# A change to a kernel

A Trainium2 kernel in raw Bass. Each change is traced through the code before it is run; then its result is given, and at the end why.

## The inputs

From the reference program:

~~~python
D_MODEL = 1024
BATCH = 1
SEQ = 512
DEPTH = 2
HEAD_DIM = 64
N_HEADS = D_MODEL // HEAD_DIM
N_MIXERS = 4
GROUP_HEADS = N_HEADS // N_MIXERS
GROUP_WIDTH = GROUP_HEADS * HEAD_DIM
D_FF = 4 * D_MODEL
NORM_EPS = 1e-6
Q_BLOCK = 128
NEG_INF = -1e30
FORCE = 1e30
TINY = 1e-30
N_BUCKETS = 32
MAX_DISTANCE = 128
N_BIAS_HEADS = 3 * GROUP_HEADS
MOBA_BLOCK = 256
MOBA_TOPK = 3
MOBA_Q_CHUNK = 64
NSA_KV_DIM = HEAD_DIM
CMP_LEN = 32
CMP_STRIDE = 16
CMP_HIDDEN = 256
SLC_LEN = 64
SLC_TOPN = 4
WINDOW = 512
DIFF_HALF = HEAD_DIM // 2
SPLIT_SIZES = ((GROUP_WIDTH,) * 3
               + (GROUP_WIDTH,) * 3
               + (GROUP_WIDTH,)
               + (NSA_KV_DIM,) * 6
               + (3 * GROUP_HEADS,)
               + (GROUP_WIDTH,) * 3)
D_IN = sum(SPLIT_SIZES)
D_FF_2 = 2816
D_POOL = 256
POOL_WINDOWS = (2, 4, 8, 16)
POOL_GROUP = D_POOL // len(POOL_WINDOWS)
D_CONV = 256
CONV_WIDTH = 3
NA_HEADS = 8
NA_HEAD_DIM = 64
D_NA = NA_HEADS * NA_HEAD_DIM
def setup_inputs(seed=0):
    out = dict(first_inputs(seed))
    for name, value in second_inputs(seed + 1).items():
        if name != "x":
            out[name + "_2"] = value
    return out
def setup_inputs(seed=0):
    import zlib
    import numpy as np
    out = dict(_drawn_inputs(seed))
    spreads = {}
    factors = {'cmp_pos_k': 23.094,
     'cmp_pos_v': 3.044,
     'diff_lambda': 15.2,
     'pool_scale_2': 3.249,
     'rpb_2': 64.0}
    for name, (base, spread) in spreads.items():
        noise = np.random.default_rng([zlib.crc32(name.encode()), seed]).standard_normal(out[name].shape)
        drawn = base * np.exp(spread * noise) if base else spread * noise
        out[name] = jnp.asarray(drawn.astype(out[name].dtype))
    for name, factor in factors.items():
        out[name] = (out[name] * factor).astype(out[name].dtype)
    return out
~~~

## The kernel

This version passes the check below. Parts that the changes do not touch are left out, as marked.

~~~python
import math
from contextlib import ExitStack
import numpy as np
import concourse.bass as bass
from concourse import mybir
ALU = mybir.AluOpType
ACT = mybir.ActivationFunctionType
AX = mybir.AxisListType
F32 = mybir.dt.float32
F32R = mybir.dt.float32r
P = 128
DEPTH = 2
SEQ = 512
D_MODEL = 1024
NT = SEQ // P
NC = D_MODEL // P
HEAD = 64
# ... lines 18 to 27 left out
CMP_LEN, CMP_STRIDE, CMP_HIDDEN = 32, 16, 256
N_CMP = (SEQ - CMP_LEN) // CMP_STRIDE + 1
CMP_PAD = 32
SLC_LEN, SLC_TOPN = 64, 4
N_SLC = SEQ // SLC_LEN
# ... lines 33 to 36 left out
GRID_H = SEQ // GRID_W
NA_HEADS, NA_PAIRS = 8, 4
# ... lines 39 to 56 left out
R_ATT, R_CMP, R_OUT = 2, 2, NC // SLOTS
R_UP, R_DOWN = PART // SLOTS, NC // SLOTS
# ... lines 59 to 71 left out
GP_SETUP = NC // 2
GP_OUT = 3 * R_ATT * 2
GP_MLP = GP_OUT + NC // 2
GP_PART1 = (PART + NC) // 2
GPS1 = GP_MLP + PARTS1 * GP_PART1
GP_FFN = sum(PARTS2) + len(PARTS2) * NC // 2
GP_PROJ = GP_FFN
GP_NA = GP_PROJ + 2
GP_OUT2 = GP_NA + 2 * NA_PAIRS
GP_FFN2 = GP_OUT2 + NC // 2
GPS2 = GP_FFN2 + GP_FFN
GP_B2 = GP_SETUP + DEPTH * GPS1
SPLITS1, SPLITS2 = 3, 4
SPLIT_B2 = DEPTH * SPLITS1 + 1
(ST_NORM, ST_SB, ST_MB, ST_DF, ST_NSA, ST_NSP, ST_OUT, ST_NORM2, ST_MLP) = (0, 1, 3, 5, 7, 8, 10, 11, 12)
STAGES1 = 13
ST_FINAL = 1 + DEPTH * STAGES1
ST_B2 = ST_FINAL + 1
(ST_FFN1, ST_LN0, ST_PROJ, ST_NA, ST_POOL, ST_OUT2, ST_LN1, ST_FFN2, ST_LN2) = (0, 1, 2, 3, 7, 8, 9, 10, 11)
# ... lines 91 to 107 left out
CONST, CONST_W = columns(ident=P, ones=P, head_ones=P, strict=SEQ, cover=N_SLC, past=NT * N_SLC,
# ... lines 109 to 113 left out
def emit(nc, x_in, weights, const_in, bucket_in, par1_in, par2_in, table_in, rpb_in, out):
    with ExitStack() as ctx:
        def sb(name, shape, dtype=F32):
            return ctx.enter_context(nc.sbuf_tensor(name, shape, dtype))
        def sem(name):
            return ctx.enter_context(nc.semaphore(name))
        bias_scratch = nc.dram_tensor("bias_scratch", (12, P, SEQ + P), F32, kind="Internal").ap()
        xT = sb("xT", [P, NC, SEQ])
        mixT = sb("mixT", [P, NC, SEQ])
# ... lines 123 to 138 left out
        rows = sb("rows", [P, 2, SEQ])
# ... lines 140 to 146 left out
        ident, ones = c("ident"), c("ones")
        space = big[:, :].rearrange("p (f s) -> p f s", s=SEQ)
# ... lines 149 to 184 left out
                    (sel_bias[:, 0, :], sel_bias[:, 1, :]), (flat2(vs_nat), flat2(vw_nat))]
        t5_nsa = side[:, 4:8, :]
        bucket = score[:, :, :].rearrange("p b s -> p (b s)")[0:N_BUCKETS + 1, 0:SEQ + P]
        vec = prob[:, :, :].rearrange("p b s -> p (b s)")[0:12, 0:SEQ + P]
# ... lines 189 to 194 stand in the diff
            assert place2[0] <= 1024
            return small[:, place2[0] - n:place2[0]]
        negmax, denom, recip = bit(STATS), bit(STATS), bit(STATS)
        lam2, lam_one, lam_scale, lam_eps, lam_tmp, subln = bit(2), bit(1), bit(1), bit(1), bit(2), bit(1)
# ... lines 199 to 220 left out
        scp = [bank("score0"), bank("score1")]
        trp = [bank("trans0"), bank("trans1")]
        outp, spare = bank("outp"), bank("spare")
        w_loaded = [sem(f"w_loaded{s}") for s in range(SLOTS)]
        pieces_done = sem("pieces_done")
        evacuated = [sem("evacuated0"), sem("evacuated1")]
        const_loaded, x_loaded, table_loaded = sem("const_loaded"), sem("x_loaded"), sem("table_loaded")
        par_loaded, rpb_loaded = sem("par_loaded"), sem("rpb_loaded")
        split_done = sem("split_done")
        op_raw, op_hi, op_lo, op_lo_pool = sem("op_raw"), sem("op_hi"), sem("op_lo"), sem("op_lo_pool")
        hid_ready, relu_ready = sem("hid_ready"), sem("relu_ready")
        bias_stored, t5_loaded, stored = sem("bias_stored"), sem("t5_loaded"), sem("stored")
# ... lines 233 to 239 stand in the diff
        qk_ready, v_ready = sem("qk_ready"), sem("v_ready")
        v_turned, v_copied = sem("v_turned"), sem("v_copied")
        pair_ready = sem("pair_ready")
        bias_ready = sem("bias_ready")
        scores_ready, biased, exped, normed = sem("scores_ready"), sem("biased"), sem("exped"), sem("normed")
        sel_ready = sem("sel_ready")
        transposed, pt_ready, pv_done = sem("transposed"), sem("pt_ready"), sem("pv_done")
        sb_scores, sb_z, sb_log, sb_arg, sb_prob = (sem("sb_scores"), sem("sb_z"), sem("sb_log"), sem("sb_arg"),
                                                    sem("sb_prob"))
        df_weight, df_sq, df_sum, df_rstd = (sem("df_weight"), sem("df_sq"),
                                                        sem("df_sum"), sem("df_rstd"))
        hid_out, hid_turned, low_cleared = sem("hid_out"), sem("hid_turned"), sem("low_cleared")
        ns_turned, ns_copied, blocks_ready, hid_copied, hid_sq, hid_poly, hid_exp, gelu_ready = (
            sem("ns_turned"), sem("ns_copied"), sem("blocks_ready"), sem("hid_copied"), sem("hid_sq"),
            sem("hid_poly"), sem("hid_exp"), sem("gelu_ready"))
        cmp_kv, cmp_copied, cmp_scores, cmp_shift, cmp_exp, pc_ready, pc_turned, pc_copied, imp_ready = (
            sem("cmp_kv"), sem("cmp_copied"), sem("cmp_scores"), sem("cmp_shift"), sem("cmp_exp"),
            sem("pc_ready"), sem("pc_turned"), sem("pc_copied"), sem("imp_ready"))
        gate_exp = sem("gate_exp")
        silu_ready = sem("silu_ready")
        pooled, pool_mm, pool_done = sem("pooled"), sem("pool_mm"), sem("pool_done")
        out_turned, out_copied = sem("out_turned"), sem("out_copied")
# ... lines 262 to 264 left out
        def settle(eng, *waits):
            waits = [(s, eng.compute_val(value)) for s, value in waits]
            eng.wait_ge(const_loaded, 16)
            for s, value in waits:
                eng.wait_ge(s, value)
        def begin(eng, stage):
            settle(eng, *[(end, stage) for end in (pe_end, act_end, dve_end, pool_end)])
        def finish(eng, end):
            eng.drain().then_inc(end, 1)
        @block.sync
        def _(sp):
            sp.dma_start(const[:, :], const_in).then_inc(const_loaded, 16)
            sp.dma_start(space[:, 0:2 * NT, :].rearrange("p (t h) s -> p t (h s)", t=NT),
# ... lines 278 to 307 left out
        def _(pe):
            def product(slot, rnd, accum, n=NC, hi=opH, lo=opL, ready=None):
                pe.wait_ge(split_done, rnd * SLOTS + slot + 1)
                for k in range(n):
                    if ready is not None:
                        pe.wait_ge(*ready(k))
# ... lines 314 to 316 left out
                    mm = pe.matmul(accum[:, :], wL[:, slot, w], hi[:, k, :], start=False, stop=k == n - 1)
                mm.then_inc(pieces_done, 1)
            def group(j, rnd, gp, n=NC, hi=opH, lo=opL, ready=None):
                pe.wait_ge(evacuated[j % 2], gp + j // 2)
                product(j, rnd, acc[j % 2], n, hi, lo, ready)
            def four(rnd, gp, n=NC, hi=opH, lo=opL, ready=None):
                for j in range(SLOTS):
                    group(j, rnd, gp, n, hi, lo, ready if j == 0 else None)
            def down(rounds, gps, hids, n):
                for r in range(R_DOWN):
                    four(r + rounds, r * 2 + gps, n, hidH, hidL,
                         (lambda k: (hid_ready, hids + k + 1)) if r == 0 else None)
# ... lines 329 to 343 stand in the diff
                mm.then_inc(ln_var, 1)
                finish(pe, pe_end)
            def project(it, rnd, gp, ready=None):
                group(0, rnd, gp, ready=ready)
                group(1, rnd, gp)
                pe.wait_ge(qk_ready, it + 1)
                def rest():
                    pe.wait_ge(v_ready, it + 1)
                    for t in range(NT):
                        mm = pe.transpose(spare[:, t * P:(t + 1) * P], vT[:, t * P:(t + 1) * P], ident)
                    mm.then_inc(v_turned, 1)
                    group(3, rnd, gp)
                    pe.wait_ge(v_copied, it + 1)
                return {1: lambda: group(2, rnd, gp), 2: rest}
            def turn_probs(m, width, tb):
                if m >= 2:
                    pe.wait_ge(pt_ready, tb + m - 1)
                for j in range(width // P):
                    mm = pe.transpose(trp[m % 2][:, j * P:(j + 1) * P], m_prob[0][:, j * P:(j + 1) * P], ident)
                mm.then_inc(transposed, 1)
            m_prob = [None]
            def apply_values(m, tb, hh, t, width, values, first=True, last=True, extra=None):
# ... lines 366 to 370 left out
                for j in range(n):
                    mm = pe.matmul(o, values(j), probT[:, m % 2, j * P:(j + 1) * P],
                                   start=first and extra is None and j == 0, stop=last and j == n - 1)
                mm.then_inc(pv_done, 1)
            def softmax_maps(mb, nb, tb, maps, after={}):
                n = len(maps)
                for i in range(n + 3):
                    if i < n:
# ... lines 379 to 381 left out
                        pe.matmul(scp[i % 2][:, 0:width], q, k, start=True, stop=True).then_inc(scores_ready, 1)
# ... lines 383 to 397 left out
            def stick_breaking(layer, pair):
                it = layer * 6 + pair
                after = project(it, layer * ROUNDS1 + pair + ROUND_SB, layer * GPS1 + pair * 2 + GP_SETUP,
                                op_ready(layer * SPLITS1))
                ub, tb = layer * (2 * U) + pair * U, layer * TRS1 + pair * U + TR_SB
                units = [(hh, t) for hh in range(2) for t in range(NT)]
                for i, (hh, t) in enumerate(units):
                    if i >= 2:
                        pe.wait_ge(sb_z, ub + i - 1)
                    pe.matmul(scp[i % 2][:, 0:(t + 1) * P], q_tile(hh, t), half_of(kT, hh)[:, 0:(t + 1) * P],
# ... lines 408 to 421 left out
            def moba(layer, pair):
                it = layer * 6 + pair + 2
                after = project(it, layer * ROUNDS1 + pair + ROUND_MB,
                                layer * GPS1 + pair * 2 + (GP_SETUP + 2 * R_ATT))
# ... lines 426 to 430 left out
            def differential(layer, pair):
                it = layer * 6 + pair + 4
                after = project(it, layer * ROUNDS1 + pair + ROUND_DF,
                                layer * GPS1 + pair * 2 + (GP_SETUP + 4 * R_ATT))
# ... lines 435 to 438 left out
                for i in range(U + 3):
                    if i < U:
                        hh, t = units[i]
                        for half in range(2):
# ... lines 443 to 446 left out
                            pe.matmul(scp[half][:, 0:(t + 1) * P], qT[at:at + DIFF_HALF, t * P:(t + 1) * P],
# ... lines 448 to 461 left out
            def nsa_select(layer):
                rnd = layer * ROUNDS1 + ROUND_CMP
                for i, to in ((1, acc[0]), (2, acc[1]), (3, spare)):
                    for t in range(NT):
                        mm = pe.transpose(to[:, t * P:(t + 1) * P], side[:, i, t * P:(t + 1) * P], ident)
                    mm.then_inc(ns_turned, 1)
# ... lines 468 to 470 left out
                for n in range(R_CMP * SLOTS):
                    s = n % SLOTS
                    pe.wait_ge(split_done, (rnd + n // SLOTS) * SLOTS + s + 1)
                    for k in range(per):
# ... lines 475 to 477 left out
                        to = scp[0][:, 0:CMP_HIDDEN]
                        pe.matmul(to, flatH[:, b], wH[:, s, w], start=l == 0, stop=False)
                        pe.matmul(to, flatH[:, b], wL[:, s, w], start=False, stop=False)
                        mm = pe.matmul(to, flatL[:, b], wH[:, s, w], start=False, stop=l == CMP_LEN - 1)
                    mm.then_inc(pieces_done, 1)
                settle(pe, (hid_out, layer + 1))
                for h in range(2):
                    mm = pe.transpose(scp[1][:, h * HEAD:(h + 1) * HEAD], rows[0:HEAD, 1, h * P:(h + 1) * P],
                                      ident[0:HEAD, 0:HEAD])
                mm.then_inc(hid_turned, 1)
                pe.wait_ge(gelu_ready, layer * 2 + 2)
                for half in range(2):
                    for h in range(2):
                        pe.matmul(half_of(scp[0], half)[:, 0:N_CMP], p1("w2k")[:, h * HEAD:(h + 1) * HEAD],
                                  gx[:, h, 0:N_CMP], start=h == 0, stop=h == 1)
                for h in range(2):
                    mm = pe.matmul(scp[1][:, 0:HEAD], h1v[:, h, :, :].rearrange("p a b -> p (a b)"),
                                   p1("w2v")[:, h * HEAD:(h + 1) * HEAD], start=h == 0, stop=h == 1)
                mm.then_inc(cmp_kv, 1)
                pe.wait_ge(cmp_copied, layer + 1)
                for t in range(NT):
                    for h in range(HEADS):
                        at = (t * PAIRS + h // 2) * CMP_PAD
                        mm = pe.matmul(trp[h % 2][:, at:at + N_CMP],
                                       half_of(side[:, 4 + h // 2, :], h % 2)[:, t * P:(t + 1) * P],
                                       half_of(kcT, h % 2)[:, 0:N_CMP], start=True, stop=True)
                mm.then_inc(cmp_scores, 1)
                for n, src, to in ((0, pc, trp[1]), (1, pcg, trp[0])):
                    pe.wait_ge(pc_ready, layer * 2 + n + 1)
                    for t in range(NT):
                        mm = pe.transpose(to[:, t * P:(t + 1) * P], src[:, t, :, :].rearrange("p a b -> p (a b)"),
                                          ident)
                    mm.then_inc(pc_turned, 1)
                    if n == 0:
                        pe.wait_ge(pc_copied, layer * 2 + 1)
                        for t in range(NT):
                            mm = pe.matmul(scp[0][:, t * N_SLC:(t + 1) * N_SLC], pcT[:, t * P:(t + 1) * P],
                                           c("cover"), start=True, stop=True)
                        mm.then_inc(imp_ready, 1)
# ... lines 517 to 532 left out
            def neighbourhood(layer, pair):
                it = layer * NA_PAIRS + pair + DEPTH * 6
                after = project(it, layer * ROUNDS2 + pair + (ROUND_B2 + ROUND_NA),
                                layer * GPS2 + pair * 2 + (GP_B2 + GP_NA))
# ... lines 537 to 542 left out
            def ffn(split, rounds, gps, hids):
                for part, (r_gu, n) in enumerate(zip(R_GU, PARTS2)):
                    with pe.Fori(0, r_gu) as r:
                        four(r + rounds, r * 2 + gps, ready=op_ready(split) if part == 0 else None)
                    down(rounds + r_gu, gps + n, hids, n)
                    rounds, gps, hids = rounds + r_gu + R_DOWN, gps + n + NC // 2, hids + n
# ... lines 549 to 551 left out
            for k in range(NC):
                if k >= 2:
                    pe.wait_ge(evacuated[k % 2], k // 2)
                for t in range(NT):
                    at = t * D_MODEL + k * P
                    mm = pe.transpose(acc[k % 2][:, t * P:(t + 1) * P], big[:, at:at + P], ident)
                mm.then_inc(x_turned, 1)
            pe.wait_ge(table_loaded, 32)
            pe.matmul(scp[0][0:12, 0:SEQ], tab33[:, :], bucket[:, 0:SEQ], start=True, stop=True)
            pe.matmul(scp[1][0:12, 0:P], tab33[:, :], bucket[:, SEQ:SEQ + P], start=True, stop=True
                      ).then_inc(vec_ready, 1)
# ... lines 563 to 569 stand in the diff
                with pe.Fori(0, PAIRS) as pair:
                    moba(layer, pair)
                with pe.Fori(0, PAIRS) as pair:
                    differential(layer, pair)
                begin(pe, stage + ST_NSA)
                nsa_select(layer)
                with pe.Fori(0, PAIRS) as pair:
                    begin(pe, stage + pair + ST_NSP)
                    nsa_pair(layer, pair)
                with pe.Fori(0, R_OUT) as r:
# ... lines 580 to 586 stand in the diff
                    gps = layer * GPS1 + part * GP_PART1 + (GP_SETUP + GP_MLP)
                    with pe.Fori(0, R_UP) as r:
# ... lines 589 to 602 stand in the diff
                with pe.Fori(0, NA_PAIRS) as pair:
                    neighbourhood(layer, pair)
                begin(pe, stage + ST_POOL)
                for i in range(2):
                    settle(pe, (pooled, layer * 2 + i + 1))
                    for g in range(2):
                        mm = pe.matmul(half_of(scp[i], g)[:, :], half_of(p2("pool_w"), g)[:, i * HEAD:(i + 1) * HEAD],
                                       half_of(score[:, i, :], g), start=True, stop=True)
                    mm.then_inc(pool_mm, 1)
                finish(pe, pe_end)
                with pe.Fori(0, R_OUT) as r:
# ... lines 614 to 623 stand in the diff
                t, half = n // 2, n % 2
                if n >= 2:
                    pe.wait_ge(out_copied, n - 1)
                for k in range(NC // 2):
                    mm = pe.transpose(acc[n % 2][:, k * P:(k + 1) * P],
                                      xT[:, half * NC // 2 + k, t * P:(t + 1) * P], ident)
                mm.then_inc(out_turned, 1)
        @block.scalar
        def _(act):
            def copy(to, src, scale=1.0):
                return act.activation(to, src, ACT.Copy, scale=scale)
            def power(rs, src, scale, eps, n_ready):
                act.activation(rs, src, ACT.Ln, scale=scale, bias=eps)
                act.drain()
                act.activation(rs, rs, ACT.Exp, scale=-0.5).then_inc(n_ready, 1)
            def op_high(src, k, n=None):
                if n is not None:
# ... lines 641 to 648 stand in the diff
                for k in range(NC):
                    op_high(to, k, n)
                finish(act, act_end)
            def layer_norm(n):
                for k in range(NC):
                    act.wait_ge(centred, n * NC + k + 1)
                    act.activation(squares[:, k, :], xT[:, k, :], ACT.Square).then_inc(ln_squared, 1)
                act.wait_ge(ln_var, n + 1)
                power(rows[:, 0, :], scp[1][:, :], 1.0 / D_MODEL, eps_ln, ln_rstd)
            def shift(n, which):
                for k in range(NC):
                    act.wait_ge(ln_scaled, n * NC + k + 1)
                    act.activation(xT[:, k, :], xT[:, k, :], ACT.Identity,
                                   bias=p2("ln_b")[:, which * NC + k:which * NC + k + 1])
                    act.drain()
                    op_high(xT, k)
                finish(act, act_end)
            def project(done, scale, to_side, side_scale, it, by_column=False):
                def out_of(j, to, s, order=None):
                    settle(act, (pieces_done, done + j + 1))
                    src = acc[j % 2][:, :]
                    if by_column and order == "tiles":
                        src = src.rearrange("p (r t c) -> p r t c", r=GRID_H, t=NT)
                        to = to.rearrange("p (t r c) -> p r t c", r=GRID_H, t=NT)
                    elif by_column and order == "columns":
                        src = src.rearrange("p (r c) -> p r c", r=GRID_H)
                        to = to.rearrange("p (c r) -> p r c", r=GRID_H)
                    return copy(to, src, s).then_inc(evacuated[j % 2], 1)
# ... lines 677 to 693 left out
            def softmax_exp(m, width, mb, to):
                act.wait_ge(biased, mb + m + 1)
                act.activation(to[:, 0:width], score[:, m % 2, 0:width], ACT.Exp,
# ... lines 697 to 739 left out
            def differential(layer, pair):
# ... lines 741 to 756 left out
                act.activation(score[:, 0, :], outp[:, :], ACT.Square).then_inc(df_sq, 1)
# ... lines 758 to 760 left out
            def nsa_select(layer):
# ... lines 762 to 771 left out
                copy(rows[0:HEAD, 1, 0:CMP_HIDDEN], scp[0][0:HEAD, 0:CMP_HIDDEN]).then_inc(hid_out, 1)
# ... lines 773 to 777 left out
                act.activation(gt[:, :, 0:N_CMP], gx[:, :, 0:N_CMP], ACT.Square).then_inc(hid_sq, 1)
# ... lines 779 to 807 left out
            def ffn(stage, rounds, count):
                begin(act, stage)
                for r_gu, n in zip(R_GU, PARTS2):
                    with act.Fori(0, r_gu) as r:
                        for j in range(2):
                            settle(act, (pieces_done, r * SLOTS + rounds * SLOTS + 2 * j + 1),
                                   *[(evacuated[1], r * 2 + count)][j:])
                            act.activation(evac[:, j, :], acc[0][:, :], ACT.Silu).then_inc(evacuated[0], 1)
# ... lines 816 to 823 left out
            for k in range(0, NC, 2):
                act.wait_ge(x_turned, k + 1)
                copy(xT[:, k, :], acc[0][:, :]).then_inc(evacuated[0], 1)
# ... lines 827 to 829 left out
            act.drain().then_inc(vec_copied, 1)
            act.wait_ge(vec_copied, 1)
# ... lines 832 to 841 left out
            with act.Fori(0, DEPTH) as layer:
# ... lines 843 to 875 left out
                with act.Fori(0, PARTS1) as part:
                    done = layer * (ROUNDS1 * SLOTS) + part * (R_PART1 * SLOTS) + ROUND_MLP * SLOTS
                    tiles = layer * (PARTS1 * PART) + part * PART
                    for j in range(PART):
# ... lines 880 to 882 left out
                        settle(act, *waits)
                        act.activation(evac[:, j % 2, :], acc[j % 2][:, :], ACT.Relu).then_inc(evacuated[j % 2], 1)
                        act.drain()
                        act.activation(hidH[:, j, :], evac[:, j % 2, :], ACT.Square).then_inc(relu_ready, 1)
# ... lines 887 to 890 left out
            with act.Fori(0, DEPTH) as layer:
# ... lines 892 to 907 left out
                for j in range(SLOTS):
                    act.wait_ge(pieces_done, layer * (ROUNDS2 * SLOTS) + (ROUND_B2 + ROUND_PROJ) * SLOTS + j + 1)
                    copy(side[:, 4 + j, :], acc[j % 2][:, :]).then_inc(evacuated[j % 2], 1)
# ... lines 911 to 941 left out
        def _(dve):
# ... lines 943 to 954 left out
            def op_low(src, n):
                for k in range(0, NC, 2):
                    settle(dve, (op_hi, n * NC + k + 1))
                    dve.tensor_tensor(opL[:, k, :], src[:, k, :], opH[:, k, :].bitcast(F32), ALU.subtract
                                      ).then_inc(op_lo, 1)
            def norm(n, gain, to, at):
                dve.wait_ge(rstd_ready, n + 1)
                for k in range(NC):
                    dve.scalar_tensor_tensor(to[:, k, :], xT[:, k, :], gain[:, k:k + 1], rows[:, 0, :],
                                             ALU.mult, ALU.mult).then_inc(op_raw, 1)
# ... lines 965 to 967 left out
            def layer_norm(n, which, at):
                dve.wait_ge(ln_summed, n + 1)
                for k in range(NC):
                    dve.scalar_tensor_tensor(xT[:, k, :], scp[0][:, :], -1.0 / D_MODEL, xT[:, k, :],
                                             ALU.mult, ALU.add).then_inc(centred, 1)
                dve.drain()
                dve.wait_ge(ln_rstd, n + 1)
                for k in range(NC):
                    dve.scalar_tensor_tensor(xT[:, k, :], xT[:, k, :],
                                             p2("ln_g")[:, which * NC + k:which * NC + k + 1], rows[:, 0, :],
                                             ALU.mult, ALU.mult).then_inc(ln_scaled, 1)
# ... lines 979 to 982 left out
            def bias_map(m, width, mb, bias, selected=None):
# ... lines 984 to 988 left out
                settle(dve, *waits)
                to, src = score[:, m % 2, 0:width], scp[m % 2][:, 0:width]
                if len(bias.shape) == 3:
                    to, src = (a.rearrange("p (k r) -> p k r", r=GRID_H) for a in (to, src))
                dve.tensor_tensor_reduce(to, src, bias, -1.0, 3e38,
                                         ALU.add, ALU.min, negmax[:, m % STATS:m % STATS + 1]).then_inc(biased, 1)
# ... lines 995 to 1010 left out
            def softmax_maps(mb, maps, after={}):
                for i in range(len(maps) + 1):
                    if i < len(maps):
                        width, bias, _, ready = maps[i]
                        bias_map(i, width, mb, bias, ready)
                    if i >= 1:
# ... lines 1017 to 1020 left out
                        dve.tensor_scalar(p, p, recip[:, m % STATS:m % STATS + 1], None, ALU.mult).then_inc(normed, 1)
# ... lines 1022 to 1032 left out
            def stick_breaking(layer, pair):
# ... lines 1034 to 1044 left out
                for hh in range(2):
# ... lines 1046 to 1053 left out
                    dve.tensor_tensor(sb_t[hh], sb_t[hh], sb_z_buf[hh], ALU.add).then_inc(sb_arg, 1)
# ... lines 1055 to 1062 left out
            def differential(layer, pair):
# ... lines 1064 to 1067 left out
                for i in range(U + 1):
# ... lines 1069 to 1072 left out
                    if i >= 1:
# ... lines 1074 to 1083 left out
                        dve.scalar_tensor_tensor(first[:, 0:w], first[:, 0:w], recip[:, m % STATS:m % STATS + 1],
                                                 second[:, 0:w], ALU.mult, ALU.subtract).then_inc(df_weight, 1)
# ... lines 1086 to 1091 left out
            def nsa_select(layer):
# ... lines 1093 to 1118 left out
                dve.tensor_tensor(g, g, x, ALU.mult).then_inc(hid_poly, 1)
# ... lines 1120 to 1155 left out
                dve.tensor_tensor(flat(pc), flat(pc), spread(csum), ALU.mult).then_inc(pc_ready, 1)
                dve.drain()
                dve.tensor_tensor(pcg[:, :, :, 0:N_CMP].rearrange("p t h n -> p (t h) n"), flat(pc),
                                  gates_of(0), ALU.mult).then_inc(pc_ready, 1)
# ... lines 1160 to 1215 left out
            def add_tile(rounds, r, j, scale):
# ... lines 1217 to 1222 left out
                ins.then_inc(evacuated[j % 2], 1)
# ... lines 1224 to 1233 left out
            def ffn(stage, rounds, silu):
                begin(dve, stage)
                for part, (r_gu, n) in enumerate(zip(R_GU, PARTS2)):
                    with dve.Fori(0, r_gu) as r:
                        for j in range(2):
# ... lines 1239 to 1241 left out
                            dve.scalar_tensor_tensor(raw[:, j, :], acc[1][:, :], 0.5, evac[:, j, :], ALU.mult,
                                                     ALU.mult).then_inc(evacuated[1], 1)
# ... lines 1244 to 1261 left out
            for k in range(1, NC, 2):
                dve.wait_ge(x_turned, k + 1)
                dve.tensor_copy(xT[:, k, :], acc[1][:, :]).then_inc(evacuated[1], 1)
# ... lines 1265 to 1277 left out
            with dve.Fori(0, DEPTH) as layer:
# ... lines 1279 to 1296 left out
                dve.tensor_tensor(lam_one, lam_one, lam_scale, ALU.mult)
                dve.tensor_scalar(lam_eps, lam_scale, lam_scale, NORM_EPS, ALU.mult, ALU.mult)
                dve.tensor_tensor(subln, p1("subln"), p1("lam_init")[:, 1:2], ALU.mult)
                norm(layer * 2, p1("norm_attn"), mixT, layer * SPLITS1)
# ... lines 1301 to 1314 left out
                begin(dve, stage + ST_OUT)
                op_low(mixT, layer * SPLITS1 + 1)
                add_out(layer * ROUNDS1 + ROUND_OUT)
                finish(dve, dve_end)
                begin(dve, stage + ST_NORM2)
                norm(layer * 2 + 1, p1("norm_mlp"), mixT, layer * SPLITS1 + 2)
                begin(dve, stage + ST_MLP)
                with dve.Fori(0, PARTS1) as part:
                    rounds = layer * ROUNDS1 + part * R_PART1 + ROUND_MLP
                    tiles = layer * (PARTS1 * PART) + part * PART
                    for j in range(PART):
                        split(rounds + j // SLOTS, j % SLOTS)
                        dve.wait_ge(relu_ready, tiles + j + 1)
                        dve.tensor_tensor(raw[:, j % 2, :], evac[:, j % 2, :], evac[:, j % 2, :], ALU.mult)
# ... lines 1329 to 1332 left out
            begin(dve, ST_FINAL)
            norm(2 * DEPTH, p1("final_norm"), xT, DEPTH * SPLITS1)
            with dve.Fori(0, DEPTH) as layer:
                stage = layer * STAGES2 + ST_B2
                ffn(stage + ST_FFN1, layer * ROUNDS2 + ROUND_B2, layer * (2 * sum(PARTS2)))
                begin(dve, stage + ST_LN0)
                dve.wait_ge(par_loaded, layer * 16 + 16 * (DEPTH + 1))
                layer_norm(layer * 3, 0, layer * SPLITS2 + SPLIT_B2)
# ... lines 1341 to 1354 left out
                for i in range(2):
# ... lines 1356 to 1358 left out
                    for w in POOL_WINDOWS[0:2 * i + 2]:
                        lo, hi = (1, 0) if w == 2 else (w // 4, w // 4)
                        to = 1 if at != 1 else 2
                        span = slice(border // 2, wide - border // 2)
                        dve.tensor_tensor(pads[to][:, span], pads[at][:, span.start - lo:span.stop - lo],
                                          pads[at][:, span.start + hi:span.stop + hi], ALU.add)
                        dve.drain()
                        at = to
                        if w in POOL_WINDOWS[2 * i:2 * i + 2]:
                            g = slice(HEAD * done, HEAD * (done + 1))
                            mean = score[g, i, :]
                            dve.tensor_tensor(mean, pads[at][g, border:border + SEQ],
                                              c("inv_count")[g, i * SEQ:(i + 1) * SEQ], ALU.mult)
# ... lines 1372 to 1375 left out
                for i in range(2):
# ... lines 1377 to 1380 left out
                    dve.tensor_tensor(z[:, 1:SEQ + 1], side[:, 4 + i, :], side[:, 6 + i, :], ALU.mult)
                    dve.drain()
                    y = mixT[:, 2 + i, :]
                    dve.tensor_scalar(y, z[:, 0:SEQ], w[:, 0:1], None, ALU.mult)
                    dve.drain()
                    for k in (1, 2):
                        dve.scalar_tensor_tensor(y, z[:, k:k + SEQ], w[:, k:k + 1], y, ALU.mult, ALU.add)
                        dve.drain()
                    dve.tensor_tensor(y, y, side[:, 2 + i, :], ALU.mult)
                finish(dve, dve_end)
                begin(dve, stage + ST_OUT2)
                op_low(mixT, layer * SPLITS2 + (SPLIT_B2 + 1))
                add_out(layer * ROUNDS2 + (ROUND_B2 + ROUND_OUT2), ALPHA)
                finish(dve, dve_end)
                begin(dve, stage + ST_LN1)
                layer_norm(layer * 3 + 1, 1, layer * SPLITS2 + (SPLIT_B2 + 2))
                ffn(stage + ST_FFN2, layer * ROUNDS2 + (ROUND_B2 + ROUND_FFN2),
                    layer * (2 * sum(PARTS2)) + sum(PARTS2))
                begin(dve, stage + ST_LN2)
# ... lines 1400 to 1405 stand in the diff
            def op_low(src, n):
                for k in range(1, NC, 2):
                    settle(pool, (op_hi, n * NC + k + 1))
                    pool.tensor_tensor(opL[:, k, :], src[:, k, :], opH[:, k, :].bitcast(F32), ALU.subtract
                                       ).then_inc(op_lo_pool, 1)
            def low_stage(stage, src, n):
# ... lines 1412 to 1417 stand in the diff
                low_stage(stage + ST_NORM, mixT, layer * SPLITS1)
                with pool.Fori(0, PAIRS) as pair:
                    idle(stage + pair + ST_SB)
                with pool.Fori(0, 2 * PAIRS) as pair:
                    idle(stage + pair + ST_MB)
                begin(pool, stage + ST_NSA)
                pool.memset(blkL[:, :, :].bitcast(F32), 0.0).then_inc(low_cleared, 1)
                finish(pool, pool_end)
                with pool.Fori(0, PAIRS) as pair:
                    begin(pool, stage + pair + ST_NSP)
                    settle(pool, (t5_loaded, layer * (T5_LOADS * 16) + pair * 16 + (2 * PAIRS * 16 + 32)))
                    mb = layer * MAPS1 + pair * (2 * U) + MAPS_NS
                    def select(n):
# ... lines 1431 to 1434 left out
                        pool.tensor_tensor(
                            sel_bias[:, n % 2, 0:w].rearrange("p (j k) -> p j k", k=SLC_LEN),
                            pair_bias[:, hh, SEQ - w:SEQ].rearrange("p (j k) -> p j k", k=SLC_LEN),
                            sel_neg[:, t, 0:w // SLC_LEN].unsqueeze(2).to_broadcast([P, w // SLC_LEN, SLC_LEN]),
                            ALU.add).then_inc(sel_ready, 1)
# ... lines 1440 to 1452 stand in the diff
                    begin(pool, stage + pair + ST_NA)
                    settle(pool, (rpb_loaded, layer * (GRID_H * 16) + GRID_H * 16))
                    for hh in range(2):
                        rel = rpb_raw[:, bass.ds(pair * 2 + hh, 1)].rearrange("p o r k -> p (o r) k")
                        for to, cols, mask in ((first_bias[:, hh], slice(NA_COLS, NA_REACH), "mask_first"),
                                               (inner_bias[:, hh], slice(0, NA_REACH), "mask_inner"),
                                               (last_bias[:, hh], slice(0, NA_EDGE), "mask_last")):
                            pool.tensor_tensor(to, rel[:, :, cols], c(mask).unsqueeze(1).to_broadcast(list(to.shape)), ALU.add)
# ... lines 1461 to 1469 stand in the diff
    nf = np.maximum(n, 1).astype(np.float32)
    large = exact + (np.log(nf / np.float32(exact)) / np.float32(math.log(MAX_DISTANCE / exact))
                     * np.float32(N_BUCKETS - exact)).astype(np.int32)
    return np.where(n < exact, n, np.minimum(large, N_BUCKETS - 1))
def _constants():
# ... lines 1475 to 1480 left out
    put("ones", np.ones((P, P)))
    put("head_ones", np.kron(np.eye(2), np.ones((HEAD, HEAD))))
# ... lines 1483 to 1528 left out
        both = np.concatenate([g[n][l].reshape(CMP_LEN, HEAD, CMP_HIDDEN).transpose(1, 0, 2)
                               for n in ("cmp_k_w1", "cmp_v_w1")], 0)
# ... lines 1531 to 1565 left out
def _parameters(g):
    a = np.zeros((DEPTH, P, PAR1_W), np.float32)
    b = np.zeros((DEPTH, P, PAR2_W), np.float32)
    def put(to, cols, l, name, v):
        lo, hi = cols[name]
        to[l, :, lo:hi] = v.reshape(P, -1)
# ... lines 1572 to 1615 left out
~~~

## The check

Each version is built for the chip and then run in the instruction-level simulator with its race detector on. The run must end, and the outputs must be finite and agree with the reference within bounds. A version can fail by a data race, a semaphore race, a deadlock, NaN or inf, wrong values, a read of memory that it has not written, or a refusal by the build. The simulator fills memory that was never written with NaN and refuses most reads of bytes that still belong to an earlier tile.

## Change 1, to the kernel above

~~~diff
--- before.py
+++ after.py
@@ -189,6 +189,8 @@
         squares = space[:, 16:16 + NC, :]
         evac = space[:, 24:26, :]
         raw = space[:, 26:28, :]
+        chunk_squares = space[:, 28:30, :]
+        stat = rows[:, 1, :]
         place2 = [0]
         def bit(n):
             place2[0] += n
@@ -233,7 +235,8 @@
         pe_end, act_end, dve_end, pool_end = sem("pe_end"), sem("act_end"), sem("dve_end"), sem("pool_end")
         x_turned, vec_ready, vec_copied, tab_set, zeroed = (sem("x_turned"), sem("vec_ready"), sem("vec_copied"),
                                                             sem("tab_set"), sem("zeroed"))
-        squared, summed, rstd_ready = sem("squared"), sem("summed"), sem("rstd_ready")
+        summed, rstd_ready = sem("summed"), sem("rstd_ready")
+        stat_ready, ln_stat_ready = sem("stat_ready"), sem("ln_stat_ready")
         ln_summed, centred, ln_squared, ln_var, ln_rstd, ln_scaled = (
             sem("ln_summed"), sem("centred"), sem("ln_squared"), sem("ln_var"), sem("ln_rstd"), sem("ln_scaled"))
         lam_dots, lam_exps = sem("lam_dots"), sem("lam_exps")
@@ -329,15 +332,12 @@
             def op_ready(n):
                 return lambda k: ((op_lo, op_lo_pool)[k % 2], n * (NC // 2) + (k // 2 + 1))
             def norm(n):
-                for k in range(NC):
-                    pe.wait_ge(squared, n * NC + k + 1)
-                    mm = pe.matmul(scp[0][:, :], ones, squares[:, k, :], start=k == 0, stop=k == NC - 1)
-                mm.then_inc(summed, 1)
+                settle(pe, (stat_ready, n + 1))
+                pe.matmul(scp[0][:, :], ones, stat, start=True, stop=True).then_inc(summed, 1)
                 finish(pe, pe_end)
             def layer_norm(n):
-                for k in range(NC):
-                    mm = pe.matmul(scp[0][:, :], ones, xT[:, k, :], start=k == 0, stop=k == NC - 1)
-                mm.then_inc(ln_summed, 1)
+                settle(pe, (ln_stat_ready, n + 1))
+                pe.matmul(scp[0][:, :], ones, stat, start=True, stop=True).then_inc(ln_summed, 1)
                 for k in range(NC):
                     pe.wait_ge(ln_squared, n * NC + k + 1)
                     mm = pe.matmul(scp[1][:, :], ones, squares[:, k, :], start=k == 0, stop=k == NC - 1)
@@ -563,7 +563,6 @@
             finish(pe, pe_end)
             with pe.Fori(0, DEPTH) as layer:
                 stage = layer * STAGES1 + 1
-                begin(pe, stage + ST_NORM)
                 norm(layer * 2)
                 with pe.Fori(0, PAIRS) as pair:
                     stick_breaking(layer, pair)
@@ -580,7 +579,6 @@
                     four(layer * ROUNDS1 + r + ROUND_OUT, layer * GPS1 + r * 2 + (GP_SETUP + GP_OUT),
                          ready=op_ready(layer * SPLITS1 + 1))
                 finish(pe, pe_end)
-                begin(pe, stage + ST_NORM2)
                 norm(layer * 2 + 1)
                 with pe.Fori(0, PARTS1) as part:
                     rounds = layer * ROUNDS1 + part * R_PART1 + ROUND_MLP
@@ -589,14 +587,12 @@
                         four(r + rounds, r * 2 + gps, ready=op_ready(layer * SPLITS1 + 2))
                     down(rounds + R_UP, gps + PART // 2, layer * (PARTS1 * PART) + part * PART, PART)
                 finish(pe, pe_end)
-            begin(pe, ST_FINAL)
             norm(2 * DEPTH)
             with pe.Fori(0, DEPTH) as layer:
                 stage = layer * STAGES2 + ST_B2
                 rounds, gps = layer * ROUNDS2 + ROUND_B2, layer * GPS2 + GP_B2
                 hids = layer * (2 * sum(PARTS2)) + DEPTH * PARTS1 * PART
                 ffn(layer * SPLITS2 + (SPLIT_B2 - 1), rounds, gps, hids)
-                begin(pe, stage + ST_LN0)
                 layer_norm(layer * 3)
                 four(rounds + ROUND_PROJ, gps + GP_PROJ, ready=op_ready(layer * SPLITS2 + SPLIT_B2))
                 finish(pe, pe_end)
@@ -614,10 +610,8 @@
                     four(rounds + r + ROUND_OUT2, gps + r * 2 + GP_OUT2,
                          ready=op_ready(layer * SPLITS2 + (SPLIT_B2 + 1)))
                 finish(pe, pe_end)
-                begin(pe, stage + ST_LN1)
                 layer_norm(layer * 3 + 1)
                 ffn(layer * SPLITS2 + (SPLIT_B2 + 2), rounds + ROUND_FFN2, gps + GP_FFN2, hids + sum(PARTS2))
-                begin(pe, stage + ST_LN2)
                 layer_norm(layer * 3 + 2)
             begin(pe, ST_END)
             for n in range(2 * NT):
@@ -641,8 +635,6 @@
                     act.wait_ge(op_raw, n * NC + k + 1)
                 copy(opH[:, k, :], src[:, k, :]).then_inc(op_hi, 1)
             def norm(n):
-                for k in range(NC):
-                    act.activation(squares[:, k, :], xT[:, k, :], ACT.Square).then_inc(squared, 1)
                 act.wait_ge(summed, n + 1)
                 power(rows[:, 0, :], scp[0][:, :], 1.0 / D_MODEL, eps_norm, rstd_ready)
             def norm_high(n, to):
@@ -1400,6 +1392,28 @@
                 layer_norm(layer * 3 + 2, 2, layer * SPLITS2 + (SPLIT_B2 + 3))
         @block.gpsimd
         def _(pool):
+            def add_chunks(gp, ready, squared):
+                for k in range(NC):
+                    settle(pool, (evacuated[k % 2], gp + (k // 2 + 1)))
+                    pool.drain()
+                    if squared:
+                        to = stat if k == 0 else chunk_squares[:, k % 2, :]
+                        pool.tensor_tensor(to, xT[:, k, :], xT[:, k, :], ALU.mult)
+                        pool.drain()
+                        if k > 0:
+                            pool.tensor_tensor(stat, stat, to, ALU.add)
+                    elif k > 0:
+                        pool.tensor_tensor(stat, xT[:, 0, :] if k == 1 else stat, xT[:, k, :], ALU.add)
+                pool.drain().then_inc(ready, 1)
+            def stat_stage(stage, gp, ready, squared):
+                begin(pool, stage)
+                add_chunks(gp, ready, squared)
+                finish(pool, pool_end)
+            def out_stage(stage, n, gp, ready, squared):
+                begin(pool, stage)
+                op_low(mixT, n)
+                add_chunks(gp, ready, squared)
+                finish(pool, pool_end)
             def idle(stage):
                 finish(pool, pool_end)
             causal = [(t + 1) * P for hh in range(2) for t in range(NT)]
@@ -1412,6 +1426,15 @@
                 begin(pool, stage)
                 op_low(src, n)
                 finish(pool, pool_end)
+            for k in range(NC):
+                pool.wait_ge(evacuated[k % 2], k // 2 + 1)
+                to = stat if k == 0 else chunk_squares[:, k % 2, :]
+                pool.tensor_tensor(to, xT[:, k, :], xT[:, k, :], ALU.mult)
+                pool.drain()
+                if k > 0:
+                    pool.tensor_tensor(stat, stat, to, ALU.add)
+                    pool.drain()
+            pool.drain().then_inc(stat_ready, 1)
             finish(pool, pool_end)
             with pool.Fori(0, DEPTH) as layer:
                 stage = layer * STAGES1 + 1
@@ -1440,13 +1463,15 @@
                     for n in range(U):
                         select(n)
                     finish(pool, pool_end)
-                low_stage(stage + ST_OUT, mixT, layer * SPLITS1 + 1)
+                gps = layer * GPS1 + GP_SETUP
+                out_stage(stage + ST_OUT, layer * SPLITS1 + 1, gps + GP_OUT, stat_ready, True)
                 low_stage(stage + ST_NORM2, mixT, layer * SPLITS1 + 2)
-                idle(stage + ST_MLP)
+                stat_stage(stage + ST_MLP, gps + (GPS1 - NC // 2), stat_ready, True)
             low_stage(ST_FINAL, xT, DEPTH * SPLITS1)
             with pool.Fori(0, DEPTH) as layer:
                 stage = layer * STAGES2 + ST_B2
-                idle(stage + ST_FFN1)
+                gps = layer * GPS2 + GP_B2
+                stat_stage(stage + ST_FFN1, gps + (GP_FFN - NC // 2), ln_stat_ready, False)
                 low_stage(stage + ST_LN0, xT, layer * SPLITS2 + SPLIT_B2)
                 idle(stage + ST_PROJ)
                 with pool.Fori(0, NA_PAIRS) as pair:
@@ -1461,9 +1486,9 @@
                     pool.drain().then_inc(bias_ready, 1)
                     finish(pool, pool_end)
                 idle(stage + ST_POOL)
-                low_stage(stage + ST_OUT2, mixT, layer * SPLITS2 + (SPLIT_B2 + 1))
+                out_stage(stage + ST_OUT2, layer * SPLITS2 + (SPLIT_B2 + 1), gps + GP_OUT2, ln_stat_ready, False)
                 low_stage(stage + ST_LN1, xT, layer * SPLITS2 + (SPLIT_B2 + 2))
-                idle(stage + ST_FFN2)
+                stat_stage(stage + ST_FFN2, gps + (GPS2 - NC // 2), ln_stat_ready, False)
                 low_stage(stage + ST_LN2, xT, layer * SPLITS2 + (SPLIT_B2 + 3))
 def _bucket(n):
     exact = N_BUCKETS // 2
~~~

### Trace

1. Hunks in order.
   - Names: `chunk_squares` = `space[:, 28:30, :]` and `stat` = `rows[:, 1, :]`.
   - Semaphores: `squared` goes; `stat_ready` and `ln_stat_ready` come.
   - PE `norm` and `layer_norm`: the first sum becomes one matmul of `ones` with `stat` into `scp[0]`, behind a wait on the new semaphores.
   - PE: `begin` goes at ST_NORM, ST_NORM2, ST_FINAL, ST_LN0, ST_LN1 and ST_LN2.
   - ACT `norm`: the Square loop goes.
   - Pool: `add_chunks`, `stat_stage`, `out_stage`, and a setup loop ending in `stat_ready`.
   - Pool stages: five idle or low stages are replaced, with thresholds from `GP_OUT`, `GPS1`, `GP_FFN`, `GP_OUT2`, `GPS2`.

2. Legality. `pool.tensor_tensor` works on `xT`, `stat` and `chunk_squares`, all SBUF fp32. The Trainium skill's PSUM page bars GpSimd from PSUM only. The matmul gives 512 fp32 columns, one 2 KiB bank, with `start=True`. These are legal. The size of `big` is on a line left out, so whether slots 28 and 29 exist or carry another alias cannot be read; no verdict is drawn from them.

3. Thresholds for ST_OUT. Setup makes 8 evacuations, 4 per parity: `GP_SETUP` = 4. Six attention pairs of four groups add 2 per parity each: `GP_OUT` = 12. In layer 0 Pool waits for k=0 on `evacuated[0]` >= 4+12+1 = 17, for k=3 on `evacuated[1]` >= 18, and for k=7 on `evacuated[1]` >= 20. PE numbers its groups `layer * GPS1 + r * 2 + (GP_SETUP + GP_OUT)` + j//2, so tile r*4+j gives the same count. The thresholds agree.

4. Thresholds elsewhere. The last MLP part's `down` starts at `GP_SETUP + GPS1 - NC // 2` for layer 0, since `GPS1 = GP_MLP + PARTS1 * GP_PART1` and each part ends with NC//2 per parity; Pool uses `gps + (GPS1 - NC // 2)`. FFN1 ends at `GP_FFN`, so its last four are from `GP_FFN - 4`. OUT2 starts at `GP_OUT2`, FFN2 ends at `GPS2`. All match.

5. Semaphore counts. Norm indices are `layer*2`, `layer*2+1`, `2*DEPTH`. Pool's increments run setup 1, ST_OUT 2, ST_MLP 3, ST_OUT 4, ST_MLP 5; PE waits for 1, 2, 3, 4, 5. For layer norm, FFN1, OUT2, FFN2 give 1, 2, 3 per layer, matching `layer * 3 + 1` onward. Each semaphore has one incrementing engine. No hang appears: Pool waits on evacuations that do not depend on the waited-for norm.

6. Pool order. Does an add read a stale `stat`? In `add_chunks` each trip starts with `pool.drain()`, and a drain stands between square and add. In the setup loop a drain follows each multiply and add. The last drain carries the increment. Closed by those drains.

7. The removed `begin` waited for `pe_end`, `act_end`, `dve_end` and `pool_end`. What remains must protect `scp[0]` from being overwritten while another engine still reads it. Take ST_NORM2: `stat_ready` = 2 comes after `begin(pool, stage + ST_OUT)`, so ACT and DVE had ended every attention stage. Readers of `scp[0]` in those stages are finished, and the visible ST_OUT work uses `acc`. That place is covered through Pool.

8. The same for ST_NORM of layer 1, ST_FINAL and the LN stages: `stat_stage` and `out_stage` each open with `begin(pool, stage)`, one stage before the PE matmul. The previous `scp[0]` readers had ended earlier stages. `stat` overwritten by the next Pool stage is likewise after `pe_end` of the earlier norm. These hold.

9. ST_NORM of layer 0 is different: its `stat_ready` = 1 comes from the setup loop, which has no `begin`. Its only waits are `pool.wait_ge(evacuated[k % 2], k // 2 + 1)`, the last being both counts at 4. What do those prove? ACT reaches `evacuated[0]` = 4 at `copy(xT[:, k, :], acc[0][:, :])` for k=6; DVE reaches `evacuated[1]` = 4 at its `tensor_copy` for k=7. Both are in their first setup loops.

10. What uses `scp[0]` in setup? PE writes `scp[0][0:12, 0:SEQ]` and `scp[1][0:12, 0:P]` from `tab33` and `bucket`, with `.then_inc(vec_ready, 1)`. Then comes `finish(pe, pe_end)`, and at once `norm(0)`: `settle(pe, (stat_ready, n + 1))` and `pe.matmul(scp[0][:, :], ones, stat, start=True, stop=True)`.

11. Who reads the bias vector out? `vec` is [12, SEQ+P] in SBUF, exactly the two results, and ACT issues `act.drain().then_inc(vec_copied, 1)` after its evacuation loop. The copy lines 827 to 829 are left out, but they sit between that loop and this drain; DMA and Pool cannot read PSUM. The semaphore names and placement put the read of `scp[0]` after `vec_ready` and after `evacuated[0]` reached 4. Even if DVE did it, its printed evacuation loop also comes first among its transfers.

12. Is there another path from that read to the PE matmul? PE waits on `const_loaded` and `stat_ready` only; its own `finish` drains PE, not ACT. Pool has no instruction ahead of its setup loop that waits on `vec_copied` or `act_end`. ACT's `finish` is no longer awaited by PE, as `begin(pe, stage + ST_NORM)` was the line that did so. If PE's table matmul is delayed by `table_loaded`, `stat_ready` can already stand at 1, and the norm matmul follows almost directly while ACT is reading.

13. The consequence: the matmul overwrites all of bank `scp[0]`, the 12 read partitions included. By the Trainium skill's PSUM page, a TensorE write and a ScalarE or VectorE read in one bank and quadrant need a semaphore, and the hardware does not arbitrate.

14. Weighing. The counts, the Pool drains and the later stages hold up. The missing order on `scp[0]` at the first norm is structural on every schedule, and it is met before any attention stage. The forecast is a race report between the copy of the bias vector and the first norm's matmul. The hidden aliases of `space` slots 28 and 29 remain a secondary uncertainty.

Verdict before the run: it fails with a data race (chance of passing: 8 in 100).

### Result

The version failed with a data race.

~~~text
PsumBankConflict: PSUM bank conflict (core 0): PE WRITE(score0) and the earlier Activation READ(score0) both use PSUM bank 2, partitions 0-31, and nothing orders them: the earlier instruction is Activation instruction #8 and engine PE is only synchronized with Activation instructions through #7.
Prior Instruction I-5902 : ACT Activation wait:S[vec_ready]>=1 out=[dt.float32@big_set+7168:[[16384, 12], [1, 512]]] in=[dt.float32@score0_set:[[512, 12], [1, 512]], 0, 1, 0] func=ActivationFunctionType.Copy 
Current Instruction I-832 :  PE Matmult wait:S[stat_ready]>=R[PE_tmp_828] out=[dt.float32@score0_set:[[512, 128], [1, 512]]] in=[dt.float32@rows_set+512:[[1024, 128], [1, 512]], dt.float32@const_set+128:[[2180, 128], [1, 128]]] start_tensor_calc=True stop_tensor_calc=True tile_size=(128, 128) tile_position=(0, 0)  update:S[summed]++1
~~~

## Trying a fix

Steps 9 to 12 found this. Instruction I-5902 is ACT's copy out of `score0` behind `vec_ready`; I-832 is the first norm's matmul behind `stat_ready`. PE knows Activation only through #7, the read is #8. One PE wait on `vec_copied` supplies the order without restoring a stage barrier.

~~~diff
--- before.py
+++ after.py
@@ -562,4 +562,5 @@
                       ).then_inc(vec_ready, 1)
             finish(pe, pe_end)
+            pe.wait_ge(vec_copied, 1)
             with pe.Fori(0, DEPTH) as layer:
                 stage = layer * STAGES1 + 1
~~~

ACT's drain raises `vec_copied` after its reads of the bias vector, so PE reaches the first norm only after them. ACT needs only `vec_ready`, which PE raised earlier, so no cycle appears. Later norms are ordered through Pool's `begin`. The risk left is a second fault that this one hid, most likely a hidden alias of slots 28 and 29 or of `rows[:, 1, :]`; that is the smaller likelihood. Chance of passing: 77 in 100.

The patched version passed the check.

The run confirms that the wait on `vec_copied` orders ACT's read before the first norm's matmul in the simulator; the patched version was not run on a chip. It cures the fault. It gives up the overlap of that one matmul with ACT's vector copy and drain, and keeps all of change 1. The message prints `vec_ready` as the wait of ACT's copy out of `score0`; that both copies stand before the drain, and that ACT waits there for nothing else, rests on left-out lines 827 to 829. Waiting there for `act_end` at 1 would likely serve too, with more order.

## Why change 1 failed

A semaphore orders only what comes before its increment. `stat_ready` follows evacuations that ACT makes before its vector copy, and PE's own `finish` drains PE alone. Before the change `begin(pe, stage + ST_NORM)` waited for `act_end`.

By the Trainium skill's PSUM page, a TensorE write and a ScalarE read overlapping in one bank and quadrant raise an error and mostly return wrong data, so on a chip the copied bias vector would most likely be wrong whenever they overlap (not run).

The trace in hindsight. Steps 9 to 12 decided it. Step 11 inferred the vector copy from names because its lines are left out; the message confirms an Activation reading 12 partitions of `score0`. The thresholds of steps 3 and 4 and the counts 1 to 5 of step 5 recount correctly. The patched version's pass settles, for the simulator, the doubt about `space` slots 28 and 29 in steps 2 and 14. The trace named no second fault, and the run of the patched version showed none.

To carry over. When a change replaces an all-engine stage wait with a narrower data semaphore, list every earlier access by another engine that conflicts with what follows, in SBUF by bytes and in PSUM by bank and quadrant, setup code included, and check that the new semaphore's chain, or some other wait, passes after each of those accesses.
